# A change to a kernel

A Trainium2 kernel in Tile for eight cores. Each change is traced through the code before it is run; then its result is given, and at the end why.

## The inputs

From the reference program:

~~~python
D_MODEL = 1024
BATCH = 1
SEQ = 256
DEPTH = 2
HEAD_DIM = 64
RWKV_HEADS = (D_MODEL // 2) // HEAD_DIM
FOX_HEADS = (D_MODEL // 2) // HEAD_DIM
RWKV_WIDTH = RWKV_HEADS * HEAD_DIM
FOX_WIDTH = FOX_HEADS * HEAD_DIM
MIX_WIDTH = RWKV_WIDTH + FOX_WIDTH
DECAY_LORA = int(max(32, round(1.8 * RWKV_WIDTH ** 0.5 / 32) * 32))
AAA_LORA = int(max(32, round(1.8 * RWKV_WIDTH ** 0.5 / 32) * 32))
GATE_LORA = int(max(32, round(0.6 * RWKV_WIDTH ** 0.8 / 32) * 32))
RWKV_COLS = 3 * RWKV_WIDTH + DECAY_LORA + AAA_LORA + GATE_LORA
FOX_COLS = 3 * FOX_WIDTH + FOX_HEADS
IN_COLS = RWKV_COLS + FOX_COLS
FOX_BLOCK = 128
CONV_WIDTH = 31
D_FF = 2816
N_EXPERTS = 8
TOP_K = 2
D_FF_EXPERT = 3584
LN_EPS = 1e-5
GN_EPS = 64e-5
DEEPNORM_ALPHA = (2.0 * DEPTH) ** 0.25
DEEPNORM_BETA = (8.0 * DEPTH) ** -0.25
N_EVEN = (DEPTH + 1) // 2
N_ODD = DEPTH // 2
kernel_name = "hybrid_rwkv7_fox_conformer_moe_deepnorm"
~~~

## The kernel

This version passes the check below.

~~~python
import math
import numpy as np
import concourse.bass as bass
from concourse import mybir
F32 = mybir.dt.float32
BF16 = mybir.dt.bfloat16
F32R = mybir.dt.float32r
U32 = mybir.dt.uint32
ACT = mybir.ActivationFunctionType
ALU = mybir.AluOpType
AX = mybir.AxisListType
ALPHA = 4.0 ** 0.25
LN_EPS = 1e-5
GN_EPS = 64e-5
KAPPA = -math.exp(-0.5)
NB = 7
FFB = 512
def input_shard_spec():
    ax = ("core_a", "core_b", "hbm")
    return {
        "rwkv_w0": (None, ax),
        "rwkv_w_up": (None, None, ax),
        "rwkv_a0": (None, ax),
        "rwkv_a_up": (None, None, ax),
        "rwkv_g_up": (None, None, ax),
        "rwkv_k_k": (None, ax, None),
        "rwkv_k_a": (None, ax, None),
        "rwkv_r_k": (None, ax, None),
        "rwkv_gn_g": (None, ax, None),
        "rwkv_gn_b": (None, ax, None),
        "fox_b_f": (None, ax),
        "ffn_w_gate": (None, None, ax),
        "ffn_w_up": (None, None, ax),
        "ffn_w_down": (None, ax, None),
        "conv_w_dw": (None, None, ax),
        "conv_b_dw": (None, ax),
        "moe_w_gate": (None, None, None, ax),
        "moe_w_up": (None, None, None, ax),
        "moe_w_down": (None, None, ax, None),
    }
def _tables():
    import ml_dtypes
    i = np.arange(128)
    s, t = i[:, None], i[None, :]
    up = (s < t)
    upi = (s <= t)
    def within(b):
        return (s // b) == (t // b)
    u16 = up & within(16)
    off = [up & within(2 * b) & ~within(b) for b in (16, 32, 64)]
    ident = np.eye(128)
    masks = [ident, up, upi]
    for m in [u16] + off:
        masks += [m, m.T]
    sel = np.zeros((128, 64))
    for r in range(8):
        for p in range(16):
            for h in range(2):
                sel[16 * r + p, 32 * h + 16 * h + p] = 1.0
    neg = np.where(t > s, -1e30, 0.0)
    ones_up = up.astype(np.float64)
    qe = np.zeros((128, 128))
    for j in range(4):
        qe[j, 32 * j:32 * j + 32] = 1.0
    ahi = (ident * ALPHA).astype(ml_dtypes.bfloat16).astype(np.float64)
    alo = (ident * ALPHA - ahi).astype(ml_dtypes.bfloat16).astype(np.float64)
    tb = np.concatenate([m.astype(np.float64) for m in masks] + [sel, neg, ones_up, np.ones((128, 128)), qe, ahi, alo], axis=1)
    quarter = np.where((s % 32) == (t % 32), 0.25, 0.0)
    tf = np.concatenate([ident, np.ones((128, 128)), quarter], axis=1).astype(np.float32)
    return tb, tf
def kernel(tc, ins, outs):
    import ml_dtypes
    nc = tc.nc
    out = outs[0]
    tb_np, tf_np = _tables()
    tb_d = nc.inline_tensor(tb_np.astype(ml_dtypes.bfloat16), name="tabb")
    tf_d = nc.inline_tensor(tf_np, name="tabf")
    NTB = tb_np.shape[1]
    NTF = tf_np.shape[1]
    pid_s = nc.sync.partition_id()
    pid_a = nc.scalar.partition_id()
    pid_g = nc.gpsimd.partition_id()
    I = {k: v for k, v in ins.items()}
    big_cm = tc.sbuf_pool(name="big", bufs=1)
    big = big_cm.__enter__()
    ps_cm = tc.psum_pool(name="ps", bufs=8)
    psp = ps_cm.__enter__()
    cnt = [0]
    def ps(dt=F32):
        cnt[0] += 1
        n = 512 if dt == F32 else 1024
        return psp.tile([128, n], dt, name="ps%d" % cnt[0], tag="ps")
    BLK = 8192
    class Region:
        def __init__(self, base, size):
            self.base, self.size, self.cur = base, size, 0
        def tile(self, shape, dt, name):
            nb = int(np.prod(shape[1:])) * (2 if dt == BF16 else 4)
            nb = (nb + 31) // 32 * 32
            assert self.cur + nb <= self.size, (name, self.cur, nb, self.size)
            t = big.tile(list(shape), dt, name=name, offset=self.base + self.cur)
            self.cur += nb
            return t
        def reset(self, at=0):
            self.cur = at
    MW = 18 * BLK
    misc = Region(MW, 206 * 1024 - MW)
    regE = Region(5 * BLK, 8 * BLK)
    regC = Region(13 * BLK, 5 * BLK)
    PT = misc.tile
    TB = PT([128, NTB], BF16, "TB")
    TF = PT([128, NTF], F32, "TF")
    o = 0
    mk = {}
    TBO = {}
    for nme in ("ident", "up", "upi", "u16", "u16L", "o16", "o16L", "o32", "o32L", "o64", "o64L"):
        mk[nme] = TB[:, o:o + 128]
        TBO[nme] = o
        o += 128
    sel = [TB[:, o:o + 32], TB[:, o + 32:o + 64]]
    o += 64
    mk["neg"] = TB[:, o:o + 128]
    mk["cup"] = TB[:, o + 128:o + 256]
    onesb = TB[:, o + 256:o + 384]
    aI = [TB[:, o + 512:o + 640], TB[:, o + 640:o + 768]]
    identb = mk["ident"]
    identf, onesf, quarter = TF[:, 0:128], TF[:, 128:256], TF[:, 256:384]
    X3 = PT([128, 8, 256], BF16, "X3")
    E5 = PT([128, 2, 20], BF16, "E5")
    regZ = Region(misc.base + misc.cur, 28 * 512)
    misc.cur += 28 * 512
    ZT = regZ.tile
    D2 = [None, None]
    D2[1] = PT([128, 2, 1024], BF16, "D2b")
    d1 = [ZT([32, 8, 128], BF16, "d1a"), PT([32, 8, 128], BF16, "d1b")]
    pp = PT([128, 2, 1024], BF16, "pp")
    yall = PT([128, 2, 128], BF16, "yall")
    x_own = ZT([32, 1024], BF16, "x_own")
    lnq = PT([128, 9, 256], BF16, "lnq")
    pcol = PT([128, 60], BF16, "pcol")
    pc = PT([128, 60], F32, "pc")
    zeros = PT([128, 2], F32, "zeros")
    zq = PT([128, 256], F32, "zq")
    zq2 = PT([128, 256], F32, "zq2")
    xq = PT([128, 256], BF16, "xq")
    own5 = PT([32, 20], BF16, "own5")
    sm = PT([128, 64], F32, "sm")
    wr = PT([128, 8, 8], BF16, "wr")
    wA = regE.tile([128, 8, 545], BF16, "wA")
    xs = regE.tile([128, 2, 1024], BF16, "xs")
    xT = regE.tile([128, 8, 256], BF16, "xT")
    w_out = regE.tile([128, 8, 1024], BF16, "w_out")
    fg = regE.tile([128, 8, 352], BF16, "fg")
    fu = regE.tile([128, 8, 352], BF16, "fu")
    fd = regE.tile([128, 3, 1024], BF16, "fd")
    x1T = regE.tile([128, 8, 8, 32], BF16, "x1T")
    D2[0] = misc.tile([128, 2, 1024], BF16, "D2a")
    RT = regC.tile
    w_up = RT([128, 64], BF16, "w_up")
    g_up = RT([96, 64], BF16, "g_up")
    gnb = RT([128, 2, 64], BF16, "gnb")
    x_d = I["x"]
    win = I["mix_w_in"]
    mu_d = I["rwkv_mu"]
    def col(c, p0, n, src, eng=None, w=1):
        (eng or nc.gpsimd).dma_start(out=pcol[p0:p0 + n, c:c + w], in_=src)
    def colv(src1d):
        return src1d.unsqueeze(1)
    def wseg(dst, src):
        return nc.sync.dma_start(out=wA[:, :, dst[0]:dst[1]], in_=src.rearrange("(c p) f -> p c f", p=128))
    mhalf = PT([128, 1], F32, "mhalf")
    nc.vector.memset(pcol[:], 0.0)
    nc.vector.memset(mhalf[:], -0.5)
    onesr = RT([64, 256], F32, "onesr")
    nc.vector.memset(onesr[:], 1.0)
    nc.scalar.dma_start(out=TB[:, 0:128], in_=tb_d[:, 0:128])
    for h in range(2):
        nc.sync.dma_start(out=xs[:, h, :], in_=x_d[0, h * 128:(h + 1) * 128, :])
    wseg((192, 256), win[0, :, 1536:1600])
    wseg((128, 192), win[0, :, bass.ds(pid_s * 64 + 1024, 64)])
    wseg((0, 64), win[0, :, bass.ds(pid_s * 64 + 512, 64)])
    r_w = wseg((64, 128), win[0, :, bass.ds(pid_s * 64, 64)])
    col(1, 64, 64, colv(mu_d[0, 1536:1600]))
    col(1, 0, 64, colv(mu_d[0, bass.ds(pid_g * 64 + 1024, 64)]))
    nc.gpsimd.dma_start(out=w_up[64:96, :], in_=I["rwkv_w_up"][0])
    nc.gpsimd.dma_start(out=w_up[96:128, :], in_=I["rwkv_a_up"][0])
    col(0, 0, 64, colv(mu_d[0, bass.ds(pid_g * 64 + 512, 64)]))
    col(0, 64, 64, colv(mu_d[0, bass.ds(pid_g * 64, 64)]))
    for c_, n_ in ((6, "rwkv_k_a"), (7, "rwkv_r_k")):
        col(c_, 0, 64, colv(I[n_][0, 0, :]))
    col(2, 0, 96, colv(mu_d[0, 1600:1696]))
    nc.gpsimd.dma_start(out=g_up[:], in_=I["rwkv_g_up"][0])
    with tc.issue_after(r_w.ins):
        col(3, 0, 64, colv(I["rwkv_w0"][0, :]), nc.scalar)
        col(4, 0, 64, colv(I["rwkv_a0"][0, :]), nc.scalar)
        col(26, 0, 1, colv(I["fox_b_f"][0, :]), nc.scalar)
        col(5, 0, 64, colv(I["rwkv_k_k"][0, 0, :]), nc.scalar)
        nc.scalar.dma_start(out=wA[:, :, 544:545], in_=win[0, :, bass.ds(pid_a + 3232, 1)].rearrange("(c p) f -> p c f", p=128))
    nc.sync.dma_start(out=TF[:], in_=tf_d[:, :])
    for q in range(2):
        wseg((352 + 64 * q, 416 + 64 * q), win[0, :, bass.ds(pid_s * 64 + 1696 + 512 * q, 64)])
    nc.sync.dma_start(out=TB[:, 128:NTB], in_=tb_d[:, 128:NTB])
    wseg((480, 544), win[0, :, bass.ds(pid_s * 64 + 1696 + 1024, 64)])
    wseg((256, 352), win[0, :, 1600:1696])
    nc.gpsimd.dma_start(out=gnb[:, 0, :], in_=I["rwkv_gn_g"][0, :, :].broadcast_to([128, 64]))
    nc.gpsimd.dma_start(out=gnb[:, 1, :], in_=I["rwkv_gn_b"][0, :, :].broadcast_to([128, 64]))
    iot8 = PT([128, 8], F32, "iot8")
    nc.gpsimd.iota(iot8[:], [[1, 8]], base=0, channel_multiplier=0, allow_small_or_imprecise_dtypes=True)
    iotab = PT([128, 256], BF16, "iotab")
    nc.gpsimd.iota(iotab[:], [[1, 256]], base=1, channel_multiplier=0, allow_small_or_imprecise_dtypes=True)
    iota5 = PT([128, 512], F32, "iota5")
    nc.gpsimd.iota(iota5[:], [[1, 512]], base=0, channel_multiplier=0, allow_small_or_imprecise_dtypes=True)
    wo = I["mix_w_out"]
    nc.sync.dma_start(out=w_out[0:64], in_=wo[0, 0:512, :].rearrange("(r p) f -> p r f", p=64))
    nc.sync.dma_start(out=w_out[64:128], in_=wo[0, 512:1024, :].rearrange("(r p) f -> p r f", p=64))
    for h in range(2):
        nc.sync.dma_start(out=x_own[16 * h:16 * h + 16, :], in_=x_d[0, bass.ds(pid_s * 16 + 128 * h, 16), :])
    nc.sync.dma_start(out=fg[:], in_=I["ffn_w_gate"][0].rearrange("(c p) f -> p c f", p=128))
    nc.sync.dma_start(out=fu[:], in_=I["ffn_w_up"][0].rearrange("(c p) f -> p c f", p=128))
    nc.sync.dma_start(out=fd[:, 0:2, :], in_=I["ffn_w_down"][0, 0:256, :].rearrange("(c p) f -> p c f", p=128))
    nc.sync.dma_start(out=fd[0:96, 2, :], in_=I["ffn_w_down"][0, 256:352, :])
    names = ["mix_ln_g", "mix_ln_b", "ffn_ln_g", "ffn_ln_b", "conv_b_pw2", "conv_post_ln_g", "conv_post_ln_b", "moe_ln_g", "moe_ln_b"]
    for n, nm in enumerate(names):
        nc.sync.dma_start(out=lnq[:, n, :], in_=I[nm][0].rearrange("(j f) -> j f", j=4).unsqueeze(1).broadcast_to([4, 32, 256]))
    col2 = PT([128, 60], BF16, "pcol2")
    pc2 = PT([128, 60], F32, "pc2")
    nc.vector.memset(col2[:], 0.0)
    nc.sync.dma_start(out=col2[:, 0:1], in_=colv(I["conv_b_pw1"][0, bass.ds(pid_s * 128, 128)]))
    nc.sync.dma_start(out=col2[:, 1:2], in_=colv(I["conv_b_pw1"][0, bass.ds(pid_s * 128 + 1024, 128)]))
    nc.sync.dma_start(out=col2[:, 2:10], in_=I["conv_ln_g"][0].rearrange("(c p) -> p c", p=128))
    nc.sync.dma_start(out=col2[:, 10:18], in_=I["conv_ln_b"][0].rearrange("(c p) -> p c", p=128))
    nc.sync.dma_start(out=col2[:, 18:49], in_=I["conv_w_dw"][0].rearrange("j c -> c j"))
    bdw = PT([1, 128], BF16, "bdw")
    nc.sync.dma_start(out=bdw[:], in_=I["conv_b_dw"][:, :])
    nc.sync.dma_start(out=wr[:], in_=I["moe_w_router"][0].rearrange("(c p) e -> p c e", p=128))
    def gate(d, g):
        if g is not None:
            tc.add_manual_dep(d.ins, g.ins.name, mybir.DependencyInfo(mybir.DependencyClass.Sync, mybir.DependencyReason.DATA), reason="pace")
    blk = {}
    NSL = 15
    def load_blk(i, g=None):
        e, k = i // 3, i % 3
        off = (i % NSL) * BLK
        if k < 2:
            if k == 0:
                t = big.tile([128, 8, 896], BF16, name="blk%d" % i, offset=off)
            else:
                t = blk[i - 1]
            src = I["moe_w_gate" if k == 0 else "moe_w_up"][0, e].rearrange("(c p) f -> p c f", p=128)
            gate(nc.sync.dma_start(out=t[:, :, 448 * k:448 * k + 448], in_=src), g)
        else:
            t = big.tile([128, 4, 1024], BF16, name="blk%d" % i, offset=off)
            wd_ = I["moe_w_down"][0, e]
            gate(nc.sync.dma_start(out=t[:, 0:3, :], in_=wd_[64:448, :].rearrange("(c p) f -> p c f", p=128)), g)
            gate(nc.sync.dma_start(out=t[:, 3, :], in_=wd_[0:128, :]), g)
        blk[i] = t
    load_blk(0)
    cc_cm = tc.collective(
        replica_groups=[list(range(8))],
        shared_outs=[d1[0][:], x1T[:], D2[0][:], d1[1][:], X3[:], D2[1][:]], sems=8)
    mm = nc.tensor.matmul
    tr = nc.tensor.transpose
    def transpose_x(src, dst, dve=False, q=False):
        for hc in range(2):
            for h in range(2):
                pt = ps(BF16)
                for c in range(4):
                    cc_ = hc * 4 + c
                    g_ = tr(pt[:, c * 128:(c + 1) * 128], tokcols(src, h, cc_) if q else src[:, h, cc_ * 128:(cc_ + 1) * 128], identb)
                o_ = dst[:, hc * 4:hc * 4 + 4, h * 128:(h + 1) * 128]
                i_ = pt[:, 0:512].rearrange("p (c t) -> p c t", c=4)
                if h == 0 or dve:
                    nc.vector.tensor_copy(o_, i_)
                else:
                    nc.scalar.copy(o_, i_)
        return g_
    identr = RT([128, 128], F32R, "identr")
    ones_r = RT([128, 64], F32R, "ones_r")
    def proj(c0, n, pout, po=0):
        for c in range(8):
            mm(pout[po:po + n, 0:256], wA[:, c, c0:c0 + n], xT[:, c, :], start=(c == 0), stop=(c == 7))
    dummy = RT([1, 1], F32, "dummy")
    omu = RT([128, 4], F32, "omu")
    hw = RT([128, 4], F32, "hw")
    kk2 = RT([64, 2], F32R, "kk2")
    cs = RT([64, 257], F32, "cs")
    zrow = ZT([1, 3, 256], F32, "zrow")
    vwa = RT([128, 256], F32, "vwa")
    kr = RT([128, 256], F32, "kr")
    wdad = RT([128, 256], BF16, "wdad")
    thw = RT([64, 256], F32, "thw")
    tha = RT([64, 256], F32, "tha")
    k0 = kr[0:64, :]
    sq = RT([64, 256], F32R, "sq")
    mb = RT([64, 6], F32, "mb")
    KH = KAPPA * 0.5
    Et = RT([64, 2, 129], F32, "Et")
    En = RT([64, 256], F32, "En")
    rn = RT([128, 2], F32, "rn")
    dg = RT([128, 2, 128], F32R, "dg")
    r0 = RT([64, 256], F32, "r0")
    kkn = RT([64, 256], F32, "kkn")
    uu = RT([64, 256], F32, "uu")
    k2 = RT([64, 256], F32, "k2")
    b2 = RT([64, 256], F32, "b2")
    KR = RT([64, 2, 2, 128], F32R, "KR")
    Bn = RT([64, 256], F32R, "Bn")
    Kk = RT([64, 256], F32R, "Kk")
    qk = ZT([64, 2, 256], BF16, "qk")
    V = nc.vector
    A_ = nc.scalar.activation
    def c2(ap):
        return ap.rearrange("p (c t) -> p c t", c=2)
    def pcc(a, b):
        V.tensor_copy(pc[:, a:b], pcol[:, a:b])
    def om(i):
        V.tensor_scalar(omu[:, i:i + 1], pc[:, i:i + 1], -1.0, 1.0, ALU.mult, ALU.add)
    def sh1(pg, n, ci, dst):
        return A_(dst[0:n, :], pg[0:n, 0:256], ACT.Identity, scale=omu[0:n, ci:ci + 1])
    def sh2(pg, n, ci, dst):
        return V.scalar_tensor_tensor(dst[0:n, 1:256], pg[0:n, 0:255], pc[0:n, ci:ci + 1], dst[0:n, 1:256], ALU.mult, ALU.add)
    def shift(pg, n, ci, dst):
        sh1(pg, n, ci, dst)
        return sh2(pg, n, ci, dst)
    early = tc.manual_schedule(engines={mybir.EngineType.PE, mybir.EngineType.DVE, mybir.EngineType.Activation, mybir.EngineType.Pool})
    early.__enter__()
    V.memset(cs[:, 0:1], 0.0)
    A_(dummy[:], mhalf[0:1, :], ACT.Exp)
    transpose_x(xs, xT, dve=True)
    pcc(1, 2)
    om(1)
    p2 = ps()
    proj(128, 128, p2)
    p1 = ps()
    proj(0, 128, p1)
    sh1(p2, 128, 1, vwa)
    pcc(3, 5)
    V.tensor_scalar(hw[0:64, 0:2], pc[0:64, 3:5], 0.5, None, ALU.mult)
    pcc(0, 1)
    om(0)
    sh2(p2, 128, 1, vwa)
    A_(wdad[64:96, :], vwa[64:96, :], ACT.Tanh)
    V.tensor_copy(wdad[96:128, :], vwa[96:128, :])
    pw = ps()
    mm(pw[0:64, 0:256], w_up[64:96, :], wdad[64:96, :], start=True, stop=True)
    pa = ps()
    mm(pa[0:64, 0:256], w_up[96:128, :], wdad[96:128, :], start=True, stop=True, tile_position=(96, 0))
    pcc(5, 6)
    V.tensor_tensor(kk2[:, 0:1], pc[0:64, 5:6], pc[0:64, 5:6], ALU.mult)
    V.tensor_tensor(kk2[:, 1:2], pc[0:64, 5:6], pc[0:64, 5:6], ALU.mult)
    pcc(26, 27)
    sh1(p1, 128, 0, kr)
    A_(thw[:], pw[0:64, 0:256], ACT.Tanh, scale=0.5, bias=hw[0:64, 0:1])
    A_(tha[:], pa[0:64, 0:256], ACT.Tanh, scale=0.5, bias=hw[0:64, 1:2])
    sh2(p1, 128, 0, kr)
    V.tensor_tensor(sq[:], k0, k0, ALU.mult)
    pss = ps()
    pF = ps()
    p4 = ps()
    for c in range(8):
        if c == 7:
            for i in range(2):
                mm(pss[:, 2 * i:2 * i + 2], sq[:, 128 * i:128 * i + 128], kk2[:], start=True, stop=True)
        mm(pF[0:1, 0:256], wA[:, c, 544:545], xT[:, c, :], start=(c == 0), stop=(c == 7))
    V.tensor_tensor_scan(cs[:, 1:257], onesr[:], thw[:], 0.0, ALU.add, ALU.add)
    V.tensor_scalar(rn[:], pss[:, 0:4:2], 1e-24, None, ALU.max)
    pow_i = nc.gpsimd.tensor_tensor(rn[:], rn[:], mhalf[:].broadcast_to([128, 2]), ALU.pow)
    mids = cs[:, 64:257:128]
    V.tensor_scalar(mb[:, 0:2], mids, -KH, None, ALU.mult)
    V.tensor_scalar(mb[:, 2:4], mids, KH, None, ALU.mult)
    V.tensor_scalar(mb[:, 4:5], cs[:, 192:193], cs[:, 64:65], KH, ALU.subtract, ALU.mult)
    pcc(6, 8)
    V.tensor_scalar(hw[0:64, 2:3], pc[0:64, 6:7], 0.5, None, ALU.mult)
    V.tensor_scalar(hw[0:64, 3:4], pc[0:64, 6:7], -0.5, 1.0, ALU.mult, ALU.add)
    nc.gpsimd.tensor_scalar(uu[:], tha[:], hw[0:64, 2:3], hw[0:64, 3:4], ALU.mult, ALU.add)
    nc.gpsimd.tensor_tensor(k2[:], k0, uu[:], ALU.mult)
    nc.scalar.copy(r0[:], kr[64:128, :])
    for i in range(2):
        A_(En[:, 128 * i:128 * i + 128], cs[:, 128 * i + 1:128 * i + 129], ACT.Exp, scale=-KH, bias=mb[:, 2 + i:3 + i])
        A_(Et[:, i, :], cs[:, 128 * i:128 * i + 129], ACT.Exp, scale=KH, bias=mb[:, i:i + 1])
    A_(mb[:, 5:6], mb[:, 4:5], ACT.Exp)
    nc.gpsimd.tensor_tensor(Kk[:], k2[:], En[:], ALU.mult)
    V.tensor_copy(identr[:], identf)
    V.tensor_copy(ones_r[:], onesf[:, 0:64])
    for i in range(2):
        V.tensor_scalar(dg[:, i, :], identf, rn[:, i:i + 1], None, ALU.mult)
    V.tensor_scalar(zrow[:, 0], pF[0:1, 0:256], pc[0:1, 26:27], None, ALU.add)
    A_(zrow[:, 1], zrow[:, 0], ACT.Abs)
    A_(zrow[:, 1], zrow[:, 1], ACT.Exp, scale=-1.0)
    V.tensor_tensor(KR[:, :, 1, :], c2(r0[:]), Et[:, :, 1:129], ALU.mult)
    pbc = ps()
    for c in range(8):
        if c == 7:
            mm(pbc[0:64, 0:256], ones_r[:], dg[:].rearrange("p a b -> p (a b)"), start=True, stop=True)
        mm(p4[:, 0:256], wA[:, c, 352:480], xT[:, c, :], start=(c == 0), stop=(c == 7))
    pM = [ps(), ps()]
    pB = [ps(), ps()]
    p53 = ps()
    for h in range(2):
        for c in range(8):
            mm(p53[:, 64 * h:64 * h + 64], xT[:, c, 128 * h:128 * h + 128], wA[:, c, 480:544], start=(c == 0), stop=(c == 7), skip_group_check=True)
    for c in range(8):
        mm(p53[0:96, 256:512], wA[:, c, 256:352], xT[:, c, :], start=(c == 0), stop=(c == 7), skip_group_check=True)
    for _ in range(2):
        mm(pB[1][:, 0:512], identb, wA[:, 0, 0:512], start=True, stop=True)
    nc.scalar.activation(qk[:, 0], p4[0:64, 0:256], ACT.Copy, scale=0.125)
    nc.scalar.copy(qk[:, 1], p4[64:128, 0:256])
    A_(zrow[:, 1], zrow[:, 1], ACT.Ln, bias=1.0)
    A_(dummy[:], mhalf[0:1, :], ACT.Exp)
    V.scalar_tensor_tensor(kkn[:], k0, pc[0:64, 5:6], pbc[0:64, 0:256], ALU.mult, ALU.mult)
    V.scalar_tensor_tensor(b2[:], tha[:], 1.0, kkn[:], ALU.add, ALU.mult)
    V.scalar_tensor_tensor(Bn[:], b2[:], -0.5, En[:], ALU.mult, ALU.mult)
    V.tensor_tensor(KR[:, :, 0, :], c2(kkn[:]), Et[:, :, 0:128], ALU.mult)
    pcc(2, 3)
    om(2)
    ch = [slice(0, 128), slice(128, 256)]
    fl = lambda ap: ap.rearrange("p a b -> p (a b)")
    for i in range(2):
        mm(pM[i][:, 128:256], KR[:, i, 0, :], Bn[:, ch[i]], start=True, stop=True)
        mm(pM[i][:, 0:128], Bn[:, ch[i]], KR[:, i, 0, :], start=True, stop=True)
    def two(ap):
        return ap.rearrange("p (a t) -> p a t", a=2)
    ML = [[None] * 4 for _ in range(2)]
    LO = [[None] * 3 for _ in range(2)]
    for i in range(2):
        for l in range(4):
            ML[i][l] = RT([128, 2, 128], F32R, "ML%d_%d" % (i, l))
        for l in range(3):
            LO[i][l] = RT([128, 2, 128], F32R, "LO%d_%d" % (i, l))
    RT3 = Region(3 * BLK, 2 * BLK).tile
    PP = [[RT3([128, 2, 128], F32R, "PP%d_%d" % (i, l)) for l in range(2)] for i in range(2)]
    WV = [ML[0][0], ML[1][0]]
    A24 = RT3([128, 2, 2, 128], F32R, "A24")
    A3 = RT3([128, 2, 128], F32R, "A3")
    m16 = TB[:, TBO["u16"]:TBO["u16"] + 256].rearrange("p (a t) -> p a t", a=2)
    for i in range(2):
        nc.vector.tensor_tensor(ML[i][0][:], two(pM[i][:, 0:256]), m16, ALU.mult)
    rawM = [RT3([128, 256], F32, "rawM%d" % i) for i in range(2)]
    def ev(i, o_, i_):
        if i == 0:
            nc.vector.tensor_copy(o_, i_)
        else:
            nc.scalar.copy(o_, i_)
    cur = [0, 0]
    def diag2(p):
        return p[:].rearrange("p (a t) -> p a t", a=4)[:, 0:4:3, :]
    def addP(i, lA, rA, lB, rB, last=False):
        pq = ps()
        old, new = PP[i][cur[i]], PP[i][1 - cur[i]]
        dv = i == 0
        mm(pq[:, 0:256], lA, rA, start=True, stop=dv, skip_group_check=True)
        if not dv:
            mm(pq[:, 0:256], identr[:], fl(old[:]), start=False, stop=True, skip_group_check=True)
        if not last:
            mm(pq[:, 256:512], lB, rB, start=True, stop=dv, skip_group_check=True)
            if not dv:
                mm(pq[:, 256:512], identr[:], fl(old[:]), start=False, stop=True, skip_group_check=True)
        src = pq[:, 0:128] if last else diag2(pq)
        d = new[:, 0, :] if last else new[:]
        o_ = old[:, 0, :] if last else old[:]
        if dv:
            nc.vector.tensor_tensor(d, src, o_, ALU.add)
        else:
            nc.scalar.copy(d, src)
        cur[i] = 1 - cur[i]
    def upd(i, ml):
        old = PP[i][cur[i]]
        addP(i, ml[:, 1, :], fl(old[:]), old[:, 0, :], fl(ml[:]))
    def sqr(i, lv):
        o_ = ML[i][lv]
        pm = ps()
        mm(pm[:, 0:256], o_[:, 1, :], fl(o_[:]), start=True, stop=True)
        mm(pm[:, 256:512], o_[:, 0, :], fl(o_[:]), start=True, stop=True)
        ev(i, ML[i][lv + 1][:], diag2(pm))
    def mW(i, l):
        old = PP[i][cur[i]]
        pm = ps()
        mm(pm[:, 0:256], LO[i][l][:, 1, :], fl(old[:]), start=True, stop=True)
        mm(pm[:, 256:512], LO[i][l][:, 0, :], fl(old[:]), start=True, stop=True)
        ev(i, WV[i][:], diag2(pm))
    def mP(i, l):
        old = PP[i][cur[i]]
        addP(i, old[:, 1, :], fl(WV[i][:]), old[:, 0, :], fl(WV[i][:]), last=(l == 2))
    fxs = [None, None]
    def fox1(h):
        n = 128 * (h + 1)
        pS2 = ps()
        qs = slice(128 * h, 128 * h + 128)
        mm(pS2[:, 0:256], qk[:, 0, qs], qk[:, 1, :], start=True, stop=False)
        mm(pS2[:, 128 * h:128 * h + 128], identb, mk["neg"], start=False, stop=False, skip_group_check=True)
        mm(pS2[:, 0:256], zr[:, 0, qs], zr[:, 2, :], start=False, stop=False)
        mm(pS2[:, 0:256], zr[:, 2, qs], zr[:, 1, :], start=False, stop=True)
        fs = ZT([128, 4], F32, "fs%d" % h)
        nc.vector.reduce_max(fs[:, 0:1], pS2[:, 0:n], axis=AX.X, negate=True)
        Pe = regE.tile([128, 256], BF16, "Pe%d" % h)
        nc.scalar.activation(Pe[:, 0:n], pS2[:, 0:n], ACT.Exp, bias=fs[:, 0:1], accum_out=fs[:, 1:2])
        nc.vector.reciprocal(fs[:, 2:3], fs[:, 1:2])
        fxs[h] = (n, fs, Pe)
    def fox2(h):
        n, fs, Pe = fxs[h]
        pT = ps(BF16)
        for kb in range(h + 1):
            tr(pT[:, 128 * kb:128 * kb + 128], Pe[:, 128 * kb:128 * kb + 128], identb)
        PeT = regE.tile([128, 256], BF16, "PeT%d" % h)
        nc.vector.tensor_copy(PeT[:, 0:n], pT[:, 0:n])
        fxs[h] = (n, fs, PeT)
    def fox3(h):
        n, fs, PeT = fxs[h]
        pO = ps()
        for kb in range(h + 1):
            mm(pO[:, 0:64], PeT[:, 128 * kb:128 * kb + 128], vf[:, kb, :], start=(kb == 0), stop=(kb == h))
        nc.vector.tensor_scalar(yall[:, h, 64:128], pO[:, 0:64], fs[:, 2:3], None, ALU.mult)
    for i in range(2):
        sqr(i, 0)
    for i in range(2):
        lm_a = nc.scalar.copy(rawM[i][:], pM[i][:, 0:256])
    for i in range(2):
        lm_p = nc.gpsimd.tensor_tensor(PP[i][0][:], ML[i][0][:], identf.unsqueeze(1).broadcast_to([128, 2, 128]), ALU.add)
    for i in range(2):
        mm(pB[i][:, 256:384], Bn[:, ch[i]], KR[:, i, 1, :], start=True, stop=True)
        mm(pB[i][:, 0:256], Kk[:, ch[i]], fl(KR[:, i]), start=True, stop=True)
    if True:
        nc.vector.scalar_tensor_tensor(zrow[:, 2], zrow[:, 0], 0.0, zrow[:, 1], ALU.min, ALU.subtract)
    zr = ZT([1, 3, 256], F32R, "zr")
    nc.vector.tensor_scalar(zr[:, 2], onesr[0:1, :], 1.0, None, ALU.mult)
    lm_v = nc.vector.tensor_tensor_scan(zr[:, 0], onesr[0:1, :], zrow[:, 2], 0.0, ALU.mult, ALU.add)
    early.__exit__(None, None, None)
    early = tc.manual_schedule(engines={mybir.EngineType.PE})
    early.__enter__()
    nc.vector.tensor_scalar(zr[:, 1], zr[:, 0], -1.0, None, ALU.mult)
    vf = ZT([128, 2, 64], BF16, "vf")
    with tc.issue_after(lm_a.ins):
        nc.scalar.copy(vf[:].rearrange("p a b -> p (a b)"), p53[:, 0:128])
    for i in range(2):
        sqr(i, 1)
    for i in range(2):
        upd(i, ML[i][1])
    for l, b in enumerate((16, 32, 64)):
        m_ = TB[:, TBO["o%d" % b]:TBO["o%d" % b] + 256].rearrange("p (a t) -> p a t", a=2)
        for i in range(2):
            nc.gpsimd.tensor_tensor(LO[i][l][:], two(rawM[i][:]), m_, ALU.mult)
    pv = ps()
    for i in range(2):
        tr(pv[:, 64 * i:64 * i + 64], vwa[0:64, 128 * i:128 * i + 128], identf[0:64, 0:64])
    tr(pv[:, 128:192], Bn[:, 0:128].bitcast(F32), identf[0:64, 0:64])
    tr(pv[:, 192:256], Kk[:, 0:128].bitcast(F32), identf[0:64, 0:64])
    VBK = RT3([128, 4, 64], F32R, "VBK")
    nc.scalar.copy(VBK[:].rearrange("p a b -> p (a b)"), pv[:, 0:256])
    gd = ZT([96, 256], F32, "gd")
    with tc.issue_after(lm_a.ins), tc.issue_after(lm_v.ins):
        shift(p53[:, 256:512], 96, 2, gd)
    nc.scalar.activation(gd[:], gd[:], ACT.Tanh, scale=0.5)
    gdb = ZT([96, 256], BF16, "gdb")
    nc.scalar.activation(gdb[:], gd[:], ACT.Copy, scale=0.5, bias=0.5)
    rk = RT3([64, 256], F32, "rk")
    with tc.issue_after(lm_p.ins):
        nc.gpsimd.tensor_tensor(rk[:], r0[:], k2[:], ALU.mult)
    for i in range(2):
        sqr(i, 2)
    for i in range(2):
        upd(i, ML[i][2])
    fox1(0)
    for i in range(2):
        nc.vector.tensor_tensor(fl(A24[:, i]), pB[i][:, 0:256], TB[:, 128:384], ALU.mult)
        nc.vector.tensor_tensor(A3[:, i, :], pB[i][:, 256:384], mk["upi"], ALU.mult)
    pS = ps()
    for i in range(2):
        mm(pS[:, i:i + 1], rk[:, 128 * i:128 * i + 128], pc[0:64, 7:8], start=True, stop=True)
    srk = RT3([128, 2], F32, "srk")
    nc.vector.tensor_copy(srk[:], pS[:, 0:2])
    pg = ps()
    for i in range(2):
        mm(pg[:, 64 * i:64 * i + 64], gdb[:, 128 * i:128 * i + 128], g_up[:], start=True, stop=True)
    gt = ZT([128, 2, 64], F32, "gt")
    nc.scalar.copy(gt[:].rearrange("p a b -> p (a b)"), pg[:, 0:128])
    G1 = RT3([128, 2, 64], F32, "G1")
    B1 = RT3([128, 2, 64], F32, "B1")
    nc.gpsimd.tensor_tensor(G1[:], gt[:], gnb[:, 0:1, :].broadcast_to([128, 2, 64]), ALU.mult)
    for i in range(2):
        nc.vector.scalar_tensor_tensor(B1[:, i, :], VBK[:, i, :].bitcast(F32), srk[:, i:i + 1], gnb[:, 1, :], ALU.mult, ALU.add)
    nc.gpsimd.tensor_tensor(B1[:], B1[:], gt[:], ALU.mult)
    for i in range(2):
        upd(i, ML[i][3])
    fox1(1)
    for i in range(2):
        mW(i, 0)
    U = RT3([128, 2, 64], F32R, "U")
    Xs = RT3([128, 2, 64], F32R, "Xs")
    px0 = ps()
    mm(px0[:, 0:64], A24[:, 0, 0, :], VBK[:, 0, :], start=True, stop=True)
    nc.vector.tensor_copy(Xs[:, 0, :], px0[:, 0:64])
    for i in range(2):
        mP(i, 0)
    fox2(0)
    for i in range(2):
        mW(i, 1)
    fox3(0)
    for i in range(2):
        mP(i, 1)
    fox2(1)
    for i in range(2):
        mW(i, 2)
    fox3(1)
    for i in range(2):
        mP(i, 2)
    S0 = RT3([64, 64], F32R, "S0")
    yw = RT3([128, 2, 64], F32, "yw")
    st6 = RT3([128, 2, 8], F32, "st6")
    for i in range(2):
        if i == 1:
            px = ps()
            mm(px[:, 0:64], A24[:, i, 0, :], VBK[:, i, :], start=True, stop=False)
            mm(px[:, 0:64], KR[:, i, 0, :], S0[:], start=False, stop=True)
            nc.vector.tensor_copy(Xs[:, i, :], px[:, 0:64])
        pu = ps()
        mm(pu[:, 0:64], PP[i][cur[i]][:, 0, :], Xs[:, i, :], start=True, stop=True)
        nc.vector.tensor_copy(U[:, i, :], pu[:, 0:64])
        if i == 0:
            pst = ps()
            mm(pst[0:64, 0:64], VBK[:, 3, :], VBK[:, 0, :], start=True, stop=False)
            mm(pst[0:64, 0:64], VBK[:, 2, :], U[:, 0, :], start=False, stop=True)
            nc.vector.tensor_scalar(S0[:], pst[0:64, 0:64], mb[:, 5:6], None, ALU.mult)
        py = ps()
        mm(py[:, 0:64], A24[:, i, 1, :], VBK[:, i, :], start=True, stop=False)
        if i == 1:
            mm(py[:, 0:64], KR[:, i, 1, :], S0[:], start=False, stop=False)
        mm(py[:, 0:64], A3[:, i], U[:, i, :], start=False, stop=True)
        nc.vector.bn_stats(st6[:, i, 0:6], py[:, 0:64])
        nc.vector.bn_aggr(st6[:, i, 6:8], st6[:, i, 0:6])
        nc.vector.tensor_scalar(st6[:, i, 7:8], st6[:, i, 7:8], GN_EPS, None, ALU.add)
        pw_i = nc.gpsimd.tensor_tensor(st6[:, i, 7:8], st6[:, i, 7:8], mhalf[:], ALU.pow)
        nc.vector.scalar_tensor_tensor(yw[:, i, :], py[:, 0:64], st6[:, i, 6:7], G1[:, i, :], ALU.subtract, ALU.mult)
        e0 = nc.vector.scalar_tensor_tensor(yall[:, i, 0:64], yw[:, i, :], st6[:, i, 7:8], B1[:, i, :], ALU.mult, ALU.add)
    early.__exit__(None, None, None)
    cc = cc_cm.__enter__()
    S_ = cc.sems
    def exchange(k, dst, src, **kw):
        inc = cc.remote_dma_broadcast_einops(dst, src, remote_sem=S_[k], **kw)
        cc.wait_inc(S_[k], inc, acquire=[dst])
    exchange(0, d1[0][:], yall[:], rearrange="R (S p) h f -> S (h p) R f")
    row_g = [None]
    def warm(n):
        junk = ps()
        for _ in range(n):
            mm(junk[:], identb, TB[:, 0:512], start=True, stop=True)
    msch = tc.manual_schedule(engines={mybir.EngineType.PE})
    msch.__enter__()
    def row_to_T(src, name):
        pt = ps(BF16)
        for c in range(8):
            row_g[0] = tr(pt[:, 32 * c:32 * c + 32], src[:, 128 * c:128 * c + 128] if len(src.shape) == 2 else src[:, c, :], identb[0:32, 0:32])
        return pt
    def resid_q(first=False, bias=None):
        pz = ps()
        for a in range(2):
            if first:
                for j in range(4):
                    mm(pz[32 * j:32 * j + 32, 0:256], aI[a][0:32, 0:32], x_own[:, 256 * j:256 * j + 256], start=(a == 0), stop=False, tile_position=(0, 32 * j), skip_group_check=True)
            else:
                mm(pz[:, 0:256], aI[a], xq[:], start=(a == 0), stop=False, skip_group_check=True)
        if bias is not None:
            mm(pz[:, 0:256], identb, lnq[:, bias, :], start=False, stop=False, skip_group_check=True)
        return pz
    def dense_q(pz, lT, w):
        for c in range(8):
            for j in range(4):
                mm(pz[32 * j:32 * j + 32, 0:256], lT[:, 32 * c:32 * c + 32], w[:, c, 256 * j:256 * j + 256],
                   start=False, stop=(c == 7), tile_position=(0, 32 * j), skip_group_check=True)
    def ln_q(pz, gi, bi, w=(0, 0)):
        if w[0]:
            warm(w[0])
        g = nc.vector.bn_stats(sm[:, 0:6], pz[:, 0:256])
        nc.vector.bn_aggr(sm[:, 6:8], sm[:, 0:6])
        nc.vector.scalar_tensor_tensor(sm[:, 7:8], sm[:, 6:7], sm[:, 6:7], sm[:, 7:8], ALU.mult, ALU.add)
        pst = ps()
        mm(pst[:, 0:2], quarter, sm[:, 6:8], start=True, stop=True)
        if w[1]:
            warm(w[1])
        nc.vector.tensor_copy(sm[:, 8:10], pst[:, 0:2])
        nc.vector.tensor_tensor(sm[:, 10:11], sm[:, 8:9], sm[:, 8:9], ALU.mult)
        v_ = nc.vector.tensor_scalar(sm[:, 11:12], sm[:, 9:10], sm[:, 10:11], LN_EPS, ALU.subtract, ALU.add)
        nc.gpsimd.tensor_tensor(sm[:, 12:13], sm[:, 11:12], mhalf[:], ALU.pow)
        with tc.issue_after(v_.ins):
            nc.vector.scalar_tensor_tensor(zq2[:], pz[:, 0:256], sm[:, 8:9], lnq[:, gi, :], ALU.subtract, ALU.mult)
        nc.vector.scalar_tensor_tensor(xq[:], zq2[:], sm[:, 12:13], lnq[:, bi, :], ALU.mult, ALU.add)
        return g
    def gather(k, X):
        exchange(k, X, xq[:], repeat="R (x p) f -> S (R p) x f", sizes={"x": 8})
    xqT = PT([128, 256], BF16, "xqT")
    def xq_T():
        ptx = ps(BF16)
        for c in range(2):
            tr(ptx[:, 0:256].rearrange("p (j c t) -> p c j t", j=4, c=2)[:, c], xq[:, 128 * c:128 * c + 128], identb)
        return nc.vector.tensor_copy(xqT[:], ptx[:, 0:256])
    def gather_T(k, XT):
        g = xq_T()
        exchange(k, XT, xqT[:], repeat="R p f -> S p R f")
        if k == 3:
            warm(7)
        return g
    def rhp(ap):
        return ap.rearrange("n (r h p) -> n r h p", r=8, h=2)
    def hrp(ap):
        return ap.rearrange("n (h r p) -> n r h p", r=8, h=2)
    def tokcols(X, h, c):
        return X[:, 2 * (c // 2) + h, 128 * (c % 2):128 * (c % 2) + 128]
    aT = PT([128, 256], BF16, "aT")
    pz = resid_q(first=True)
    pt = row_to_T(d1[0], "y")
    regC.reset()
    pw1 = RT([128, 8, 256], BF16, "pw1")
    x2T = RT([128, 8, 8, 32], BF16, "x2T")
    hp = RT([128, 288], BF16, "hp")
    hc = RT([128, 2, 128], BF16, "hc")
    diag = RT([128, 31, 128], BF16, "diag")
    cn = RT([32, 1024], BF16, "cn")
    pw2 = RT([128, 8, 1024], BF16, "pw2")
    w1 = I["conv_w_pw1"]
    for a in range(2):
        gate(nc.sync.dma_start(out=pw1[:, :, 128 * a:128 * a + 128], in_=w1[0, :, bass.ds(pid_s * 128 + 1024 * a, 128)].rearrange("(c p) f -> p c f", p=128)), e0)
    load_blk(1, e0)
    nc.vector.tensor_copy(pc2[:], col2[:])
    for j in range(31):
        nc.scalar.activation(diag[:, j, :], identb, ACT.Copy, scale=pc2[:, 18 + j:19 + j])
    nc.vector.tensor_copy(aT[:], pt[:, 0:256])
    dense_q(pz, aT, w_out)
    ln_q(pz, 0, 1)
    g1_ = gather_T(1, x1T[:].rearrange("p r c t -> p r (c t)"))
    hT = regE.tile([128, 3, 256], BF16, "hTf")
    sg = regE.tile([128, 2, 256], F32, "sgf")
    fw = (128, 128, 96)
    for i in (2, 3, 4, 5):
        load_blk(i, g1_)
    for t in range(3):
        pgu = ps()
        n = fw[t]
        for a, w in enumerate((fg, fu)):
            for c in range(8):
                g_ = mm(pgu[0:n, 256 * a:256 * a + 256], w[:, c, 128 * t:128 * t + n], x1T[:, :, c, :], start=(c == 0), stop=(c == 7))
        nc.scalar.activation(sg[0:n, t % 2], pgu[0:n, 0:256], ACT.Silu)
        nc.vector.tensor_tensor(hrp(hT[0:n, t, :]), rhp(sg[0:n, t % 2]), rhp(pgu[0:n, 256:512]), ALU.mult)
    pds = [ps() for _ in range(4)]
    for t in range(3):
        for h in range(2):
            for q in range(2):
                n = fw[t]
                pd = pds[2 * h + q]
                mm(pd[:], hT[0:n, t, 128 * h:128 * h + 128], fd[0:n, t, 512 * q:512 * q + 512], start=(t == 0), stop=(t == 2))
                if t == 2:
                    if q == 0:
                        g2_ = nc.vector.tensor_copy(pp[:, h, 0:512], pd[:])
                    else:
                        nc.scalar.copy(pp[:, h, 512:1024], pd[:])
    exchange(2, D2[0][:], pp[:], rearrange="R (S p) h f -> S (R p) h f")
    def sum_q(D):
        pz = resid_q()
        for h in range(2):
            for j in range(4):
                row_g[0] = mm(pz[32 * j:32 * j + 32, 0:256], sel[h], D[:, h, 256 * j:256 * j + 256], start=False, stop=(h == 1), tile_position=(0, 32 * j), skip_group_check=True)
        return pz
    pz = sum_q(D2[0])
    msch.__exit__(None, None, None)
    cc_cm.__exit__(None, None, None)
    cc_cm = tc.collective(replica_groups=[list(range(8))], shared_outs=[x2T[:], d1[1][:], X3[:], D2[1][:], D2[0][:], E5[:]], sems=6)
    cc = cc_cm.__enter__()
    S_ = [None] * 3 + list(cc.sems)
    msch = tc.manual_schedule(engines={mybir.EngineType.PE})
    msch.__enter__()
    load_blk(6, ln_q(pz, 2, 3, (2, 4)))
    g3_ = gather_T(3, x2T[:].rearrange("p r c t -> p r (c t)"))
    pca, pcg = ps(), ps()
    for c in range(8):
        g_ = mm(pcg[:, 0:256], pw1[:, c, 128:256], x2T[:, :, c, :], start=(c == 0), stop=(c == 7))
    for c in range(8):
        mm(pca[:, 0:256], pw1[:, c, 0:128], x2T[:, :, c, :], start=(c == 0), stop=(c == 7))
    gate(nc.sync.dma_start(out=pw2[:], in_=I["conv_w_pw2"][0].rearrange("(c p) f -> p c f", p=128)), g3_)
    load_blk(7, g3_)
    hb = PT([128, 4], F32, "hb")
    nc.vector.tensor_scalar(hb[:, 0:2], pc2[:, 0:2], 0.5, None, ALU.mult)
    nc.vector.memset(hp[:, 0:32], 0.0)
    nc.scalar.activation(hrp(zq[:]), rhp(pcg[:, 0:256]), ACT.Tanh, scale=0.5, bias=hb[:, 1:2])
    nc.vector.tensor_scalar(hrp(zq2[:]), rhp(pca[:, 0:256]), 0.5, hb[:, 0:1], ALU.mult, ALU.add)
    nc.vector.scalar_tensor_tensor(hp[:, 32:288], zq[:], 1.0, zq2[:], ALU.add, ALU.mult)
    for h in range(2):
        pc_ = ps()
        mm(pc_[:, 0:128], onesb[0:1, :], bdw[:], start=True, stop=False)
        for j in range(31):
            o0 = 2 + j + 128 * h
            mm(pc_[:, 0:128], hp[:, o0:o0 + 128], diag[:, j, :], start=False, stop=(j == 30))
        g4_ = nc.vector.tensor_copy(hc[:, h, :], pc_[:, 0:128])
    exchange(4, d1[1][:], hc[:], rearrange="R (S p) h f -> S (h p) R f")
    dd = d1[1][:].rearrange("p r f -> p (r f)")
    for q in range(2):
        nc.vector.bn_stats(sm[0:32, 16 + 6 * q:22 + 6 * q], dd[:, 512 * q:512 * q + 512])
    for i in (8, 9, 10):
        load_blk(i, g4_)
    nc.vector.bn_aggr(sm[0:32, 28:30], sm[0:32, 16:28])
    nc.vector.tensor_scalar(sm[0:32, 29:30], sm[0:32, 29:30], LN_EPS, None, ALU.add)
    nc.gpsimd.tensor_tensor(sm[0:32, 30:31], sm[0:32, 29:30], mhalf[0:32, :], ALU.pow)
    nc.vector.tensor_scalar(cn[:], dd, sm[0:32, 28:29], sm[0:32, 30:31], ALU.subtract, ALU.mult)
    pz = resid_q(bias=4)
    pt = row_to_T(cn, "cn")
    aT2 = PT([128, 256], BF16, "aT2")
    for c in range(8):
        nc.scalar.activation(aT2[:, 32 * c:32 * c + 32], pt[:, 32 * c:32 * c + 32], ACT.Silu, scale=pc2[:, 2 + c:3 + c], bias=pc2[:, 10 + c:11 + c])
    dense_q(pz, aT2, pw2)
    ln_q(pz, 5, 6)
    gather(5, X3[:])
    xq_T()
    plg = ps()
    for j in range(4):
        for c in range(2):
            mm(plg[0:32, 0:8], xqT[:, 64 * j + 32 * c:64 * j + 32 * c + 32], wr[:, 2 * j + c, :], start=(j + c == 0), stop=(j + c == 4))
    rt = PT([32, 8], F32, "rt")
    ri = PT([32, 8], U32, "ri")
    rf = PT([32, 2], F32, "rf")
    dl = PT([32, 1], F32, "dl")
    nc.vector.max(rt[:], plg[0:32, 0:8])
    nc.vector.max_index(ri[:], rt[:], plg[0:32, 0:8])
    nc.vector.tensor_copy(rf[:], ri[:, 0:2])
    nc.vector.tensor_tensor(own5[:, 0:16].rearrange("p (k e) -> p k e", k=2), iot8[0:32, :].unsqueeze(1).broadcast_to([32, 2, 8]), rf[:].unsqueeze(2).broadcast_to([32, 2, 8]), ALU.is_equal)
    nc.vector.tensor_tensor(dl[:], rt[:, 0:1], rt[:, 1:2], ALU.subtract)
    nc.vector.tensor_copy(own5[:, 16:17], dl[:])
    g5_ = nc.vector.tensor_tensor(own5[:, 17:18], dl[:], own5[:, 16:17], ALU.subtract)
    nc.gpsimd.memset(own5[:, 18:20], 0.0)
    exchange(8, E5[:], own5[:], repeat="R (h p) f -> S (R p) h f", sizes={"h": 2})
    warm(4)
    msch.__exit__(None, None, None)
    CR = {e: [e.to_reg(v) for v in (1, 2, 256)] for e in (nc.tensor, nc.vector, nc.scalar)}
    regS = Region(15 * BLK, 3 * BLK)
    mg = PT([128, 2, 2, 8], F32, "mg")
    gk = PT([128, 2, 2], F32, "gk")
    th = PT([128, 2, 2], F32, "th")
    base = PT([128, 9], F32, "base")
    nc.gpsimd.memset(base[:], 0.0)
    cnti = PT([1, 2, 8], mybir.dt.int32, "cnti")
    me = E5[:, :, 0:16].rearrange("p h (k e) -> p h k e", k=2)
    mb16 = PT([128, 2, 8], BF16, "mb16")
    nc.vector.tensor_tensor(mb16[:], me[:, :, 0, :], me[:, :, 1, :], ALU.add)
    for i in (11, 12, 13, 14):
        load_blk(i, g5_)
    ppos = ps()
    mm(ppos[:, 0:8], mk["cup"], mb16[:, 0, :], start=True, stop=True)
    mm(ppos[:, 8:16], mk["cup"], mb16[:, 1, :], start=True, stop=False)
    mm(ppos[:, 8:16], onesb, mb16[:, 0, :], start=False, stop=True)
    pct = ps()
    for h in range(2):
        mm(pct[:, 0:8], onesb, mb16[:, h, :], start=(h == 0), stop=(h == 1))
    nc.vector.tensor_scalar(cnti[:, 0, :], pct[0:1, 0:8], 1.0, None, ALU.max)
    nc.vector.tensor_tensor_scan(base[:, 1:9], onesf[:, 0:8], pct[:, 0:8], 0.0, ALU.mult, ALU.add)
    nc.vector.tensor_copy(cnti[:, 1, :], base[0:1, 0:8])
    posm = PT([128, 2, 8], F32, "posm")
    nc.vector.scalar_tensor_tensor(posm[:], ppos[:, 0:16].rearrange("p (h e) -> p h e", h=2), 1.0, mb16[:], ALU.add, ALU.mult)
    Pd = regS.tile([128, 4, 2, 256], BF16, "Pd")
    xgs = [regS.tile([128, 8, 256], BF16, "xg%d" % q) for q in range(2)]
    yT = regS.tile([128, 8, 768], BF16, "yT")
    regZ.reset()
    hms = [ZT([128, 4, 256], BF16, "hm%d" % q) for q in range(2)]
    sgs = ZT([128, 4, 256], BF16, "sg2")
    ups = ZT([128, 4, 256], BF16, "up2")
    PdT = ZT([128, 4, 256], BF16, "PdT")
    ysts = [PT([128, 8, 256], BF16, "yst%d" % q) for q in range(2)]
    for q in range(2):
        with tc.issue_after(pw_i.ins):
            nc.gpsimd.memset(ysts[q][:], 0.0)
    Pg = [ZT([128, 2, 512], BF16, "Pg%d" % k) for k in range(2)]
    with tc.issue_after(pw_i.ins):
        nc.gpsimd.memset(sgs[:], 0.0)
        nc.gpsimd.memset(ups[:], 0.0)
    for q in range(2):
        nc.gpsimd.memset(hms[q][64:128, 3, :], 0.0)
    SR = {}
    ci = cnti[:].rearrange("p a e -> p (a e)")
    BS = {}
    def shapes(e, et):
        _, vals = nc.values_load_multi_w_load_instructions(ci, [et], min_val=0, max_val=512, skip_runtime_bounds_check_because="counts and their prefix sums are at most 512")
        for x in range(8):
            BS[e, x] = (vals[x], vals[8 + x])
    def shape_of(x):
        for e in (nc.tensor, nc.scalar, nc.vector):
            c1, c2, c256 = CR[e]
            n = BS[e, x][0]
            rs = [e.shape_register(4 * x + q) for q in range(2)]
            e.move_shape(rs, [[(c1, n)], [(c1, n), (c256, c2)]])
            SR[e, x] = rs
    BP = []
    def dy(e, x, ap, k=0):
        return ap.shape_from_register(SR[e, x][k])
    def disp_mask(x):
        for h in range(2):
            nc.vector.tensor_scalar(Pd[:, x % 4, h, :], iotab[:], posm[:, h, x:x + 1], None, ALU.is_equal)
    def disp_T():
        for j in range(4):
            pt = ps()
            for h in range(2):
                for k in range(2):
                    mm(pt[:, 128 * h:128 * h + 128], Pg[k][:, h, 128 * j:128 * j + 128], identb, start=(k == 0), stop=(k == 1))
            nc.scalar.copy(PdT[:, j, :], pt[:, 0:256])
    def disp(x):
        shape_of(x)
        xg = xgs[x % 2]
        for cp in range(4):
            pgx = ps()
            for k in range(2):
                c = 2 * cp + k
                for h in range(2):
                    mm(dy(nc.tensor, x, pgx[:, 256 * k:256 * k + 256]), tokcols(X3, h, c), dy(nc.tensor, x, Pd[:, x % 4, h, :]), start=(h == 0), stop=(h == 1))
            o_, i_ = xg[:, 2 * cp:2 * cp + 2, :], two(pgx[:])
            if cp % 2 == 0:
                nc.vector.tensor_copy(dy(nc.vector, x, o_, 1), dy(nc.vector, x, i_, 1))
            else:
                nc.scalar.activation(dy(nc.scalar, x, o_, 1), dy(nc.scalar, x, i_, 1), ACT.Copy)
    evl = [None]
    def gup(x):
        xg, hm = xgs[x % 2], hms[x % 2]
        gu = blk[3 * x]
        def tile_(po, w):
            for c in range(8):
                mm(dy(nc.tensor, x, po), w(c), dy(nc.tensor, x, xg[:, c, :]), start=(c == 0), stop=(c == 7))
        def silu(o_, i_, k=0):
            nc.scalar.activation(dy(nc.scalar, x, o_, k), dy(nc.scalar, x, i_, k), ACT.Silu)
        def win(k):
            return lambda c: gu[:, c, 128 * k:128 * k + 128]
        bA, bB, bC, bD = ps(), ps(), ps(), ps()
        for k in range(2):
            tile_(bA[:, 256 * k:256 * k + 256], win(k))
        A, B = two(bA[:]), two(bB[:])
        silu(sgs[0:64, 0:2, :], A[64:128], 1)
        silu(sgs[64:128, 0, :], A[0:64, 1])
        silu(sgs[0:64, 3, :], A[0:64, 0])
        for k in range(2):
            tile_(bB[:, 256 * k:256 * k + 256], win(2 + k))
        silu(sgs[64:128, 1:3, :], B[0:64], 1)
        silu(sgs[0:64, 2, :], B[64:128, 0])
        nc.vector.tensor_copy(dy(nc.vector, x, ups[0:64, 3, :]), dy(nc.vector, x, B[64:128, 1]))
        for k in range(2):
            tile_(bC[:, 256 * k:256 * k + 256], win(4 + k))
        nc.vector.tensor_copy(dy(nc.vector, x, ups[:, 0:2, :], 1), dy(nc.vector, x, two(bC[:]), 1))
        nc.vector.tensor_tensor(hm[:, 0:2, :], sgs[:, 0:2, :], ups[:, 0:2, :], ALU.mult)
        tile_(bD[:, 0:256], win(6))
        nc.vector.tensor_copy(dy(nc.vector, x, ups[:, 2, :]), dy(nc.vector, x, bD[:, 0:256]))
        nc.vector.tensor_tensor(hm[:, 2, :], sgs[:, 2, :], ups[:, 2, :], ALU.mult)
        evl[0] = nc.vector.tensor_tensor(hm[0:64, 3, :], sgs[0:64, 3, :], ups[0:64, 3, :], ALU.mult)
    def down(x):
        hm, wd, yst = hms[x % 2], blk[3 * x + 2], ysts[x % 2]
        for cp in range(4):
            pd = ps()
            for i in range(2):
                c = 2 * cp + i
                for k in range(4):
                    mm(dy(nc.tensor, x, pd[:, 256 * i:256 * i + 256]), wd[:, k, 128 * c:128 * c + 128], dy(nc.tensor, x, hm[:, k, :]), start=(k == 0), stop=(k == 3))
            e = nc.vector if cp % 2 == 0 else nc.scalar
            o_, i_ = dy(e, x, yst[:, 2 * cp:2 * cp + 2, :], 1), dy(e, x, two(pd[:]), 1)
            if cp % 2 == 0:
                nc.vector.tensor_copy(o_, i_)
            else:
                nc.scalar.activation(o_, i_, ACT.Copy)
                if x == 7:
                    evl[0] = nc.vector.tensor_copy(yT[:, 2 * cp - 2:2 * cp + 2, bass.ds(BS[nc.vector, x][1], 256)], yst[:, 2 * cp - 2:2 * cp + 2, :])
        if x < 6:
            nc.gpsimd.tensor_copy(yT[:, :, bass.ds(BP[0][x], 256)], yst[:])
        elif x == 6:
            nc.vector.tensor_copy(yT[:, :, bass.ds(BS[nc.vector, x][1], 256)], yst[:])
    msch = tc.manual_schedule(engines={mybir.EngineType.PE})
    msch.__enter__()
    shapes(nc.tensor, mybir.EngineType.PE)
    BP.append(nc.values_load_multi_w_load_instructions(cnti[:, 1, 0:7], [mybir.EngineType.Pool], min_val=0, max_val=512, skip_runtime_bounds_check_because="prefix sums of the counts are at most 512")[1])
    shapes(nc.scalar, mybir.EngineType.Activation)
    for x in range(3):
        disp_mask(x)
        if x == 1:
            shapes(nc.vector, mybir.EngineType.DVE)
    nc.vector.tensor_tensor(th[:, :, 0:1], E5[:, :, 16:17], E5[:, :, 17:18], ALU.add)
    nc.scalar.activation(th[:, :, 1:2], th[:, :, 0:1], ACT.Tanh, scale=0.5)
    nc.vector.tensor_scalar(gk[:, :, 0:1], th[:, :, 1:2], 0.5, 0.5, ALU.mult, ALU.add)
    nc.vector.tensor_scalar(gk[:, :, 1:2], th[:, :, 1:2], -0.5, 0.5, ALU.mult, ALU.add)
    gpos = PT([128, 2, 8], F32, "gpos")
    gs = PT([128, 2, 2], F32, "gs")
    nc.vector.tensor_tensor(gpos[:], ppos[:, 0:16].rearrange("p (h e) -> p h e", h=2), base[:, 0:8].unsqueeze(1).broadcast_to([128, 2, 8]), ALU.add)
    nc.vector.tensor_tensor(mg[:], me, gpos[:].unsqueeze(2).broadcast_to([128, 2, 2, 8]), ALU.mult)
    nc.vector.reduce_sum(gs[:].rearrange("p h k -> p (h k)"), mg[:].rearrange("p h k e -> p (h k) e"), axis=AX.X)
    disp(0)
    for x in range(8):
        if x < 7:
            disp(x + 1)
            if x < 5:
                disp_mask(x + 3)
        if x in (1, 2):
            pass
        gup(x)
        if x in (2, 3, 4, 5):
            h, k = x // 2 - 1, x % 2
            if True:
                nc.gpsimd.tensor_scalar(Pg[k][:, h, :], iota5[:], gs[:, h, k:k + 1], gk[:, h, k:k + 1], ALU.is_equal, ALU.mult)
        if x > 0:
            down(x - 1)
            if x - 1 < 3:
                for i in range(3):
                    load_blk(15 + 3 * (x - 1) + i)
    disp_T()
    down(7)
    ys = big.tile([128, 4, 1024], BF16, name="ys", offset=9 * BLK)
    def untr(j):
        for q in range(2):
            pt = ps(BF16)
            for c in range(4):
                tr(pt[:, 128 * c:128 * c + 128], yT[:, 4 * q + c, 128 * j:128 * j + 128], identb)
            if q == 0:
                nc.vector.tensor_copy(ys[:, j, 0:512], pt[:, 0:512])
            else:
                nc.scalar.copy(ys[:, j, 512:1024], pt[:, 0:512])
    warm(3)
    with tc.issue_after(evl[0].ins):
        untr(0)
    untr(1)
    cmb = [ps() for _ in range(4)]
    for j in range(4):
        for h in range(2):
            for q in range(2):
                c = cmb[2 * h + q]
                mm(c[:], PdT[:, j, 128 * h:128 * h + 128], ys[:, j, 512 * q:512 * q + 512], start=(j == 0), stop=(j == 3), skip_group_check=True)
                if j == 3:
                    if q == 0:
                        nc.vector.tensor_copy(pp[:, h, 0:512], c[:])
                    else:
                        nc.scalar.copy(pp[:, h, 512:1024], c[:])
        if j < 2:
            untr(j + 2)
    msch.__exit__(None, None, None)
    exchange(6, D2[1][:], pp[:], rearrange="R (S p) h f -> S (R p) h f")
    pz = sum_q(D2[1])
    ln_q(pz, 7, 8)
    xf = D2[0][:].rearrange("p h (a f) -> p (h a) f", f=256)
    gather(7, xf)
    nc.sync.dma_start(out=out[0].rearrange("(h q) (j f) -> q j h f", h=2, j=4), in_=xf.rearrange("p (j h) f -> p j h f", h=2))
    cc_cm.__exit__(None, None, None)
    ps_cm.__exit__(None, None, None)
    big_cm.__exit__(None, None, None)
~~~

## The check

Each version is built for the chip and then run in the instruction-level simulator with its race detector on. The run must end, and the outputs must be finite and agree with the reference within bounds. A version can fail by a data race, a semaphore race, a deadlock, NaN or inf, wrong values, a read of memory that it has not written, or a refusal by the build. The simulator fills memory that was never written with NaN and refuses most reads of bytes that still belong to an earlier tile. Tile gives a tile its slot at its first write; tiles of one tag take their slots in the order in which the code first writes them, while other ready work may be reordered; a deadlock over slots is found when the kernel is built.

## Change 1, to the kernel above

~~~diff
--- before.py
+++ after.py
@@ -249,10 +249,12 @@
             src = I["moe_w_gate" if k == 0 else "moe_w_up"][0, e].rearrange("(c p) f -> p c f", p=128)
             gate(nc.sync.dma_start(out=t[:, :, 448 * k:448 * k + 448], in_=src), g)
         else:
-            t = big.tile([128, 4, 1024], BF16, name="blk%d" % i, offset=off)
+            t = blk[i - NSL] if i >= NSL else big.tile([128, 4, 1024], BF16, name="blk%d" % i, offset=off)
             wd_ = I["moe_w_down"][0, e]
             gate(nc.sync.dma_start(out=t[:, 0:3, :], in_=wd_[64:448, :].rearrange("(c p) f -> p c f", p=128)), g)
-            gate(nc.sync.dma_start(out=t[:, 3, :], in_=wd_[0:128, :]), g)
+            if i < NSL:
+                (nc.gpsimd if i < 8 else nc.vector).memset(t[64:128, 3, :], 0.0)
+            gate(nc.sync.dma_start(out=t[0:64, 3, :], in_=wd_[0:64, :]), g)
         blk[i] = t
     load_blk(0)
     cc_cm = tc.collective(
~~~

### Trace

1. The diff, in order.
 - Down-weight tile: for i >= 15 `load_blk` takes `blk[i - NSL]` in place of a new `big.tile` at the same offset.
 - Chunk 3: a bf16 memset of `t[64:128, 3, :]`, only for i < 15, on Pool (i = 2, 5) or VectorE (i = 8, 11, 14).
 - The chunk 3 DMA shrinks from rows 0..127 over 128 partitions to rows 0..63 over `t[0:64, 3, :]`.
 - No PSUM bank, semaphore or pool tag is named.

2. Do the values survive? Each core holds 3584/8 = 448 rows. `t[:, 0:3, :]` takes rows 64..447 (384 = 3 x 128). Chunk 3 needs rows 0..63. `down` multiplies `wd[:, k, ...]` by `hm[:, k, :]` over all 128 partitions, and `nc.gpsimd.memset(hms[q][64:128, 3, :], 0.0)` zeroes the matching activations; `gup` writes only `hm[0:64, 3, :]`. Formerly rows 64..127 were multiplied by zero there; now zero meets zero. The product is identical, and the memset means that no unwritten NaN enters it.

3. Which tiles are reused? k = 2 gives i = 2, 5, 8, 11, 14, 17, 20, 23. For 17, 20, 23 the sources are `blk[2]`, `blk[5]`, `blk[8]`, all down tiles of shape [128, 4, 1024]. Offsets agree: 17 % 15 = 2, 20 % 15 = 5, 23 % 15 = 8. All three keys exist, since loads up to 14 precede the expert loop.

4. Do the zeros last until experts 5, 6, 7? A gate/up tile is 8 x 896 x 2 = 14336 bytes, below two 8192-byte blocks: `blk0` ends at 14336, `blk2` starts at 16384; `blk15` has the same extent. `blk18` covers 24576..38912, below 40960 where `blk5` starts; `blk21` covers 49152..63488, below 65536 for `blk8`. `ys` at 9*BLK starts at 73728, where `blk8` ends. Nothing rewrites the zeroed halves, and the reload touches only chunks 0..2 and partitions 0..63 of chunk 3.

5. Can the reload overtake a reader? `load_blk(17)` is written after `down(0)`, `load_blk(20)` after `down(1)`, `load_blk(23)` after `down(2)`. The new DMA now writes the very tile those matmuls read, so Tile's write-after-read tracking supplies the wait.

6. The memset carries no `gate`. Can it strike older data? Old occupants:
 - Block 2 (16384..24576): none.
 - Block 5 (40960..49152): `wA`, 8720 bytes, last read by PE in `early`.
 - Block 8 (65536..73728): `w_out`, at 57888..74272, read by the first `dense_q`.
 - Block 11 (90112..98304): `fd`, `x1T`, `Pe`/`PeT`. `x1T` is filled by exchange 1, which is waited, and then read by the FFN.
 - Block 14 (114688..122880): in the second regC layout `hp`, `hc` and `diag`; `x2T` ends at exactly 114688. Earlier regC tiles are older still.
 A release depends on all accessors of the old tile, the send of `hc` included. The `pace` edge only delays the transfers and is not what protects the bytes.

7. Does a second writer on another engine miss the slot wait? Memset and DMAs write disjoint bytes on different queues, so either may run first. Tile's tracking covers each access to the allocated tile, not just one queue; `xg` likewise gets disjoint first writes from VectorE and ScalarE over old regC bytes. The matmuls in `down` read all of `wd` and so wait for both writers.

8. Could a memset deadlock its queue? For their bytes, the Pool ones wait for nothing, or for the users of `wA`, the last of which are PE reads in `early`. The VectorE ones wait for PE reads and the send of `hc`, all issued earlier in the code; none needs later VectorE work. The `manual_schedule` blocks around these loads pin PE only.

9. Are the operands legal? Memset of SBUF bf16 on Pool and VectorE starts at partition 64; no PSUM is involved. The Trainium skill's SBUF page wants an operand start at a multiple of its element size; chunk 3 begins at byte 6144 of the tile, which is aligned. The DMA sides are both 64 x 1024. No space is added: three tile declarations vanish.

10. Weighing: no fault has been found. The riskiest new access is the ungated VectorE memset in block 14 over `diag`, closed by the release of that tile after its last accessors. The reused zero half is closed by the offset arithmetic of step 4. The forecast is a pass.

Verdict before the run: it passes the check (chance of passing: 88 in 100).

### Result

The version passed the check.

## Why change 1 passed

A near version read memory that it had not written, or went out of bounds:

~~~text
concourse.bass_interp.WorkerFailure: Worker process crashed during simulation: 1 (exit code 1), 2 (exit code 1), 3 (exit code 1), 4 (exit code 1), 5 (exit code 1), 6 (exit code 1), 7 (exit code 1), 8 (exit code 1)
Worker 1 raised RuntimeError: Attempt to read data for sbuf tensor blk17_1625 (id: 166) accessed memory that's potentially conflicting with
- blk2_787 (line 252, id: 128)
(The other workers' errors are in this exception's `raised`, and on stderr.)
~~~

From that version to this one:

~~~diff
--- before.py
+++ after.py
@@ -250,5 +250,5 @@
             gate(nc.sync.dma_start(out=t[:, :, 448 * k:448 * k + 448], in_=src), g)
         else:
-            t = big.tile([128, 4, 1024], BF16, name="blk%d" % i, offset=off)
+            t = blk[i - NSL] if i >= NSL else big.tile([128, 4, 1024], BF16, name="blk%d" % i, offset=off)
             wd_ = I["moe_w_down"][0, e]
             gate(nc.sync.dma_start(out=t[:, 0:3, :], in_=wd_[64:448, :].rearrange("(c p) f -> p c f", p=128)), g)
~~~

The zero half of chunk 3 is the easiest place to break. `(nc.gpsimd if i < 8 else nc.vector).memset(t[64:128, 3, :], 0.0)` runs only under `if i < NSL:`, so loads 17, 20 and 23 never write partitions 64..127 of chunk 3. `down` still reads all 128 partitions through `wd[:, k, 128 * c:128 * c + 128]`. `t = blk[i - NSL] if i >= NSL else big.tile(...)` keeps this right: those loads get `blk[2]`, `blk[5]` and `blk[8]` themselves, so the bytes still belong to the tile that the memset wrote.

The near version declared a fresh tile at the same offset. Its message names the pair: a read of `blk17_1625` met bytes of `blk2_787`. The part left unwritten in the new tile is the upper half of chunk 3. The zeros may still have lain there, but the rule, from the task's statement of the check and from the message, goes by the owning tile.

Nothing between overwrites the zeros: `blk15` ends at 14336 below 16384, `blk18` at 38912 below 40960, `blk21` at 63488 below 65536, and `ys` starts at 73728, where `blk8` ends. The other operand is zero too, by `nc.gpsimd.memset(hms[q][64:128, 3, :], 0.0)`. A chip run is not run.

The trace in hindsight. The forecast was right. Steps 3 and 4 carry it: `blk[2]`, `blk[5]` and `blk[8]` exist, and no tile written between reaches their bytes.

Step 10 gives too little reason: "closed by the offset arithmetic of step 4". That arithmetic holds equally in the near version, which failed; the deciding fact is that the tile itself is reused, which step 3 shows but no step ties to the read check.

Step 6's list for block 11, "`fd`, `x1T`, `Pe`/`PeT`", is incomplete: `hTf` lies at 97824..99360 and enters 90112..98304. Its PE readers come before that memset in the code, so the conclusion stands.

The pass settles the doubts of steps 6 to 8 for the simulator only.

To carry over. When an initialisation is kept only for the first load of a slot, check that later loads use the same tile object as well as the same offset, and that nothing between writes the initialised bytes.
